# A change to a kernel

A Trainium2 kernel in Tile. Each change is traced through the code before it is run; then its result is given, and at the end why.

## The inputs

From the reference program:

~~~python
D_MODEL = 1024
BATCH = 1
SEQ = 1024
DEPTH = 1
CHUNK = 64
D_MIX = D_MODEL
HEAD_DIM = 64
SGU_WIDTH = D_MIX // 4
SGU_HEADS = SGU_WIDTH // HEAD_DIM
SGU_BLOCK = 128
S5_WIDTH = D_MIX // 4
S5_GROUP = 16
S5_N_GROUPS = S5_WIDTH // S5_GROUP
S5_STATE = 64
S5_DT_MIN = 0.001
S5_DT_MAX = 0.1
ATTN_WIDTH = D_MIX // 2
ATTN_HEADS = ATTN_WIDTH // HEAD_DIM
BAND_CHUNKS = 9
BAND = BAND_CHUNKS * CHUNK
MAX_REL = 256
IN_COLS = 2 * SGU_WIDTH + S5_WIDTH + 3 * ATTN_WIDTH
OUT_NORM_GROUP = 64
N_EXPERT_GROUPS = 4
EXPERTS_PER_GROUP = 4
N_EXPERTS = N_EXPERT_GROUPS * EXPERTS_PER_GROUP
TOP_K = 2
D_EXPERT = D_MODEL // 4
EPS = 1e-6
NEG_INF = -1e30
kernel_name = "hybrid_chunk_causal_parallel_heads_hmoe"
~~~

The reference program's inputs, by name, type and shape:

~~~text
x: float32 [1, 1024, 1024]
norm_mix: float32 [1, 1024]
w_in: float32 [1, 1024, 2304]
sgu_norm: float32 [1, 256]
sgu_w: float32 [1, 4, 128, 128]
sgu_b: float32 [1, 4, 128]
s5_lambda_re: float32 [1, 16, 64]
s5_lambda_im: float32 [1, 16, 64]
s5_log_dt: float32 [1, 16]
s5_b_re: float32 [1, 16, 64, 16]
s5_b_im: float32 [1, 16, 64, 16]
s5_c_re: float32 [1, 16, 16, 64]
s5_c_im: float32 [1, 16, 16, 64]
s5_d: float32 [1, 256]
s5_glu_w: float32 [1, 256, 256]
s5_glu_b: float32 [1, 256]
q_norm: float32 [1, 64]
k_norm: float32 [1, 64]
rel_bias: float32 [1, 8, 513]
out_norm: float32 [1, 1024]
w_out: float32 [1, 1024, 1024]
norm_ffn: float32 [1, 1024]
router_group_w: float32 [1, 1024, 4]
router_group_b: float32 [1, 4]
router_expert_w: float32 [1, 4, 1024, 4]
router_expert_b: float32 [1, 4, 4]
w_gate: float32 [1, 16, 1024, 256]
w_up: float32 [1, 16, 1024, 256]
w_down: float32 [1, 16, 256, 1024]
~~~

## The kernel

This version passes the check below.

~~~python
import concourse.bass as bass
import concourse.tile as tile
from concourse import mybir
F32 = mybir.dt.float32
F32R = mybir.dt.float32r
BF = mybir.dt.bfloat16
I32 = mybir.dt.int32
AF = mybir.ActivationFunctionType
OP = mybir.AluOpType
AX = mybir.AxisListType
PSUM = bass.MemoryType.PSUM
DRAM = bass.MemoryType.DRAM
S = 1024
D = 1024
KD = 8
NT = 8
NH = 8
NG = 16
NE = 16
EPS = 1e-6
BIG = 1e30
MAGIC_I = 1597463007.0
RND = 12582912.0
SLOTS = 40
def trunk(tc, A, dbg=None, upto="all"):
    nc = tc.nc
    pe, dve, act, pool, sp = nc.tensor, nc.vector, nc.scalar, nc.gpsimd, nc.sync
    stack = []
    def enter(cm):
        stack.append(cm)
        return cm.__enter__()
    consts = enter(tc.tile_pool(name="consts", bufs=1))
    slots = enter(tc.tile_pool(name="slots", bufs=SLOTS))
    raws = enter(tc.tile_pool(name="raws", bufs=4))
    small = enter(tc.tile_pool(name="small", bufs=4))
    work = enter(tc.tile_pool(name="work", bufs=2))
    psum = enter(tc.tile_pool(name="psum", bufs=1, space=PSUM))
    dram = enter(tc.tile_pool(name="dram", bufs=1, space=DRAM))
    def const(name, shape, dt=F32):
        return consts.tile(shape, dt, name=name)
    def slot(name, shape, dt=F32):
        return slots.tile(shape, dt, name=name, tag="slot")
    def raw(name, shape):
        return raws.tile(shape, F32, name=name, tag="raw")
    def big(name, shape, dt=F32):
        return psum.tile(shape, dt, name=name, tag="big", bufs=3)
    def acc(name, shape, dt=F32):
        return psum.tile(shape, dt, name=name, tag="acc", bufs=2)
    def bc(ap, shape):
        return ap.to_broadcast(shape)
    def dump(name, view):
        if dbg is not None and name in dbg:
            sp.dma_start(dbg[name], view)
    side = []
    def tick(n=1):
        while n and side:
            try:
                next(side[0])
                n -= 1
            except StopIteration:
                side.pop(0)
    def f32(ap):
        return ap.bitcast(F32)
    def rsqrt(out, ss, n, mean):
        p = out.shape[0]
        h = small.tile([128, 16], F32, name="rq_h", tag="rq_h")
        a = small.tile([128, 16], F32, name="rq_a", tag="rq_a")
        y = small.tile([128, 16], F32, name="rq_y", tag="rq_y")
        h, a, y = h[:p, :n], a[:p, :n], y[:p, :n]
        dve.tensor_scalar(h, ss, mean, EPS, op0=OP.mult, op1=OP.add)
        dve.tensor_scalar(y.bitcast(I32), h.bitcast(I32), -0.5, MAGIC_I, op0=OP.mult, op1=OP.add)
        for it in range(3):
            dve.scalar_tensor_tensor(a, y, -0.5, h, op0=OP.mult, op1=OP.mult)
            dve.tensor_tensor(a, a, y, op=OP.mult)
            dve.scalar_tensor_tensor(out if it == 2 else y, a, 1.5, y, op0=OP.add, op1=OP.mult)
    def split(hi, lo, src, eng_lo=None):
        act.activation(hi, src, AF.Copy)
        (eng_lo or dve).tensor_tensor(lo, src, f32(hi), op=OP.subtract)
    def mm3(out, ah, al, bh, bl, first, last):
        pe.matmul(out, ah, bh, start=first, stop=False)
        pe.matmul(out, ah, bl, start=False, stop=False)
        pe.matmul(out, al, bh, start=False, stop=last)
    x = A["x"].rearrange("b s d -> (b s) d")
    xt = {}
    def load_x(tb):
        t = slot("xt", [128, D])
        sp.dma_start(t, x[tb * 128:(tb + 1) * 128, :])
        return t
    iot = const("iot", [128, 128], I32)
    pool.iota(iot, pattern=[[1, 128]], base=0, channel_multiplier=-1)
    ident = const("ident", [128, 128])
    dve.tensor_scalar(ident, iot, 0.0, None, op0=OP.is_equal)
    def junk():
        return work.tile([128, D], BF, name="junk", tag="w2")
    def bcast_row(name, src, n):
        t = slot(name, [128, n])
        act.dma_start(t, bass.AP(tensor=src.tensor, offset=src.offset, ap=[[0, 128], [1, n]]))
        return t
    gmix = bcast_row("gmix", A["norm_mix"], D)
    hT = [slot(f"hTh{k}", [128, S], F32R) for k in range(KD)]
    lT = [slot(f"hTl{k}", [128, S], F32R) for k in range(KD)]
    w_in = A["w_in"]
    def load_w(c0, n):
        his, los = [], []
        per = 1024 // n
        for r in range(KD // per):
            rw = raw("rw", [128, per, n])
            sp.dma_start(rw, w_in[r * per * 128:(r + 1) * per * 128, c0:c0 + n]
                         .rearrange("(k p) c -> p k c", p=128))
            h = slot("wh", [128, per, n], F32R)
            l = slot("wl", [128, per, n], F32R)
            split(h, l, rw)
            his += [h[:, i] for i in range(per)]
            los += [l[:, i] for i in range(per)]
        return his, los
    def proj(out, sel, w):
        his, los = w
        for k in range(KD):
            mm3(out, hT[k][:, sel], lT[k][:, sel], his[k], los[k], k == 0, k == KD - 1)
    gz = []
    def sgu_proj(tb):
        a = acc("pj", [128, 512])
        proj(a, slice(tb * 128, (tb + 1) * 128), W["sgu"])
        if tb % 2 == 0:
            gz.append(slot("gz", [128, 2, 512]))
        act.activation(gz[tb // 2][:, tb % 2], a, AF.Gelu_apprx_tanh)
    W = {}
    for pr in range(4):
        xs = [load_x(2 * pr), load_x(2 * pr + 1)]
        ss = small.tile([128, 2], F32, name="ssx")
        rs = small.tile([128, 2], F32, name="rsx")
        for q in range(2):
            act.activation(junk(), xs[q], AF.Square, accum_out=ss[:, q:q + 1])
        rsqrt(rs, ss, 2, 1.0 / D)
        xn = []
        for q in range(2):
            t = slot("xn", [128, D])
            dve.scalar_tensor_tensor(t, xs[q], rs[:, q:q + 1], gmix, op0=OP.mult, op1=OP.mult)
            xn.append(t)
        for kq in range(2):
            p = big("hTp", [128, 4, 256])
            for q in range(2):
                for k in range(4):
                    kk = 4 * kq + k
                    pe.transpose(p[:, k, q * 128:(q + 1) * 128], xn[q][:, kk * 128:(kk + 1) * 128], ident)
            for k in range(4):
                kk = 4 * kq + k
                sl = slice(pr * 256, (pr + 1) * 256)
                split(hT[kk][:, sl], lT[kk][:, sl], p[:, k])
        if pr == 0:
            W["sgu"] = load_w(0, 512)
        sgu_proj(2 * pr)
        sgu_proj(2 * pr + 1)
    gsgu = bcast_row("gsgu", A["sgu_norm"], 256)
    sgb = const("sgb", [128, 4])
    act.dma_start(sgb, A["sgu_bT"])
    wsr = slot("wsr", [128, 2, 4, 128])
    act.dma_start(wsr[:, 0], A["sgu_wT"])
    pool.memset(wsr[64:128, 0, :, 0:64], 0.0)
    wsh = slot("wsh", [128, 2, 4, 128], F32R)
    split(wsh[:, 0], wsh[:, 1], wsr[:, 0])
    oa = []
    def sgu():
        for tq in range(2):
            gq_ = gz[2 * tq:2 * tq + 2]
            sv = small.tile([128, 4], F32, name="sv")
            rv = small.tile([128, 4], F32, name="rv")
            vn = slot("vn", [128, 4, 256])
            vh = slot("vh", [128, 4, 256], F32R)
            vl = slot("vl", [128, 4, 256], F32R)
            for t in range(4):
                g = gq_[t // 2][:, t % 2, 256:512]
                dve.tensor_tensor_reduce(out=vn[:, t], in0=g, in1=g, scale=1.0, scalar=0.0, op0=OP.mult, op1=OP.add,
                                         accum_out=sv[:, t:t + 1])
            rsqrt(rv, sv, 4, 1.0 / 256)
            for t in range(4):
                dve.scalar_tensor_tensor(vn[:, t], gq_[t // 2][:, t % 2, 256:512], rv[:, t:t + 1], gsgu,
                                         op0=OP.mult, op1=OP.mult)
            split(vh, vl, vn)
            yield
            p = big("sgup", [128, 4, 4, 64])
            for h in range(4):
                hs = slice(h * 64, (h + 1) * 64)
                mm3(p[:, h], wsh[:, 0, h], wsh[:, 1, h], vh[:, :, hs], vl[:, :, hs], True, True)
            o = slot("oa", [128, 4, 256])
            for h in range(4):
                hs = slice(h * 64, (h + 1) * 64)
                for t in range(2):
                    dve.scalar_tensor_tensor(o[:, 2 * t:2 * t + 2, hs], p[:, h, 2 * t:2 * t + 2], sgb[:, h:h + 1],
                                             gq_[t][:, :, hs], op0=OP.add, op1=OP.mult)
            yield
            if dbg is not None and "o_a" in dbg:
                sp.dma_start(dbg["o_a"].rearrange("(t p) c -> p t c", p=128)[:, 4 * tq:4 * tq + 4], o)
            sq = slot("sqa", [128, 16, 64])
            of = o.rearrange("p t (g c) -> p (t g) c", c=64)
            act.activation(sq, of, AF.Square)
            so = small.tile([128, 16], F32, name="so")
            ro = small.tile([128, 16], F32, name="ro")
            dve.tensor_reduce(so, sq, axis=AX.X, op=OP.add)
            rsqrt(ro, so, 16, 1.0 / 64)
            dve.tensor_tensor(of, of, bc(ro[:, :, None], [128, 16, 64]), op=OP.mult)
            oa.append(o)
            yield
    side.append(sgu())
    W["s5"] = load_w(512, 256)
    z5 = [slot(f"z5_{i}", [128, 8, 8, 16]) for i in range(2)]
    for j in range(8):
        a = acc("pj", [128, 256])
        proj(a, slice(j, S, 8), W["s5"])
        for i in range(2):
            act.activation(z5[i][:, :, 7 - j, :], a[:, i * 128:(i + 1) * 128].rearrange("p (g h) -> p g h", g=8), AF.Copy)
        tick()
    carve = {"t": slot("s5c", [128, 1024]), "o": 0}
    def tmp(shape, p=128):
        n = 1
        for q in shape[1:]:
            n *= q
        o = carve["o"]
        carve["o"] = o + n
        assert o + n <= 1024
        v = carve["t"][0:p, o:o + n]
        if len(shape) == 3:
            v = v.rearrange("p (a b) -> p a b", a=shape[1])
        if len(shape) == 4:
            v = v.rearrange("p (a b c) -> p a b c", a=shape[1], b=shape[2])
        return v
    lam = const("lam", [128, 2, NG])
    act.dma_start(lam, A["lam2"])
    ldt = const("ldt", [128, NG])
    act.dma_start(ldt, bass.AP(tensor=A["log_dt"].tensor, offset=A["log_dt"].offset, ap=[[0, 128], [1, NG]]))
    bc_in = slot("bc_in", [128, 4, NG, 16])
    act.dma_start(bc_in, A["bc2"])
    d5 = const("d5", [16, NG])
    act.dma_start(d5, A["s5_dT"])
    dt = const("dt5", [128, NG])
    act.activation(dt, ldt, AF.Exp)
    th = const("th5", [128, NG])
    dve.tensor_tensor(th, lam[:, 1], dt, op=OP.mult)
    lr = const("lr5", [128, NG])
    dve.tensor_tensor(lr, lam[:, 0], dt, op=OP.mult)
    I2PI_H = 0.159149169921875
    I2PI_L = 0.15915494309189535 - I2PI_H
    thh = const("thh", [128, NG], F32R)
    dve.tensor_copy(thh, th)
    thl = const("thl", [128, NG])
    dve.tensor_tensor(thl, th, f32(thh), op=OP.subtract)
    tA = const("tA", [128, NG])
    dve.tensor_scalar(tA, f32(thh), I2PI_H, None, op0=OP.mult)
    tB = const("tB", [128, NG])
    dve.tensor_scalar(tB, th, I2PI_L, None, op0=OP.mult)
    dve.scalar_tensor_tensor(tB, thl, I2PI_H, tB, op0=OP.mult, op1=OP.add)
    tH = const("tH", [128, NG], F32R)
    dve.tensor_copy(tH, tA)
    tL = const("tL", [128, NG])
    dve.tensor_tensor(tL, tA, f32(tH), op=OP.subtract)
    dve.tensor_tensor(tL, tL, tB, op=OP.add)
    kio = const("kio", [128, 9])
    pool.iota(kio, pattern=[[1, 9]], base=0, channel_multiplier=0, allow_small_or_imprecise_dtypes=True)
    cio = const("cio", [128, 24])
    pool.iota(cio[:, 0:8], pattern=[[128, 8]], base=0, channel_multiplier=0, allow_small_or_imprecise_dtypes=True)
    pool.iota(cio[:, 8:24], pattern=[[8, 16]], base=0, channel_multiplier=0, allow_small_or_imprecise_dtypes=True)
    SC = 6.283185
    def angles(eng, cs, mul, g0, ng, n, t1, t2):
        sh = [128, ng, n]
        m = bc(mul[:, None, :], sh)
        eng.tensor_tensor(t1, bc(f32(tH)[:, g0:g0 + ng, None], sh), m, op=OP.mult)
        eng.tensor_scalar(t2, t1, RND, RND, op0=OP.add, op1=OP.subtract)
        eng.tensor_tensor(t1, t1, t2, op=OP.subtract)
        eng.tensor_tensor(t2, bc(tL[:, g0:g0 + ng, None], sh), m, op=OP.mult)
        eng.tensor_tensor(t1, t1, t2, op=OP.add)
        eng.tensor_scalar(t2, t1, RND, RND, op0=OP.add, op1=OP.subtract)
        eng.tensor_tensor(cs[:, 1], t1, t2, op=OP.subtract)
        eng.tensor_scalar(t1, cs[:, 1], 0.25, None, op0=OP.add)
        eng.tensor_scalar(t2, t1, RND, RND, op0=OP.add, op1=OP.subtract)
        eng.tensor_tensor(cs[:, 0], t1, t2, op=OP.subtract)
        act.activation(cs, cs, AF.Sin, scale=SC)
    ak = const("ak", [128, 2, NG, 9])
    o_rot = carve["o"]
    at1 = tmp([128, NG, 9])
    at2 = tmp([128, NG, 9])
    angles(dve, ak, kio, 0, NG, 9, at1, at2)
    carve["o"] = o_rot
    rot = const("rot", [128, 2, NG, 24])
    ct1 = tmp([128, NG, 24])
    ct2 = tmp([128, NG, 24])
    angles(dve, rot, cio, 0, NG, 24, ct1, ct2)
    carve["o"] = o_rot
    rad = const("rad", [128, NG])
    mag = tmp([128, NG, 9])
    dve.tensor_tensor(mag, bc(lr[:, :, None], [128, NG, 9]), bc(kio[:, None, :], [128, NG, 9]), op=OP.mult)
    act.activation(mag, mag, AF.Exp)
    dve.tensor_copy(rad, mag[:, :, 8])
    for q in range(2):
        dve.tensor_tensor(ak[:, q], ak[:, q], mag, op=OP.mult)
    akr, aki = ak[:, 0], ak[:, 1]
    kap = const("kap", [128, 2, NG])
    den = tmp([128, NG])
    nr = tmp([128, NG])
    t0 = tmp([128, NG])
    dve.tensor_tensor(den, lam[:, 0], lam[:, 0], op=OP.mult)
    dve.tensor_tensor(t0, lam[:, 1], lam[:, 1], op=OP.mult)
    dve.tensor_tensor(den, den, t0, op=OP.add)
    dve.reciprocal(den, den)
    dve.tensor_scalar(nr, akr[:, :, 1], -1.0, None, op0=OP.add)
    dve.tensor_tensor(kap[:, 0], nr, lam[:, 0], op=OP.mult)
    dve.tensor_tensor(t0, aki[:, :, 1], lam[:, 1], op=OP.mult)
    dve.tensor_tensor(kap[:, 0], kap[:, 0], t0, op=OP.add)
    dve.tensor_tensor(kap[:, 1], aki[:, :, 1], lam[:, 0], op=OP.mult)
    dve.tensor_tensor(t0, nr, lam[:, 1], op=OP.mult)
    dve.tensor_tensor(kap[:, 1], kap[:, 1], t0, op=OP.subtract)
    for q in range(2):
        dve.tensor_tensor(kap[:, q], kap[:, q], den, op=OP.mult)
    sgn = const("sgn", [128, 1])
    dve.memset(sgn[0:64], -1.0)
    dve.memset(sgn[64:128], 1.0)
    nsgn = const("nsgn", [128, 1])
    dve.tensor_scalar(nsgn, sgn, -1.0, None, op0=OP.mult)
    bcm = slot("bcm", [128, 4, NG, 16])
    bx, by = bc_in[:, 0], bc_in[:, 1]
    sh = [128, NG, 16]
    kr_b, ki_b = bc(kap[:, 0, :, None], sh), bc(kap[:, 1, :, None], sh)
    kt = tmp([128, NG, 16])
    kis = const("kis", [128, 1, NG])
    dve.tensor_scalar(kis[:, 0], kap[:, 1], sgn, None, op0=OP.mult)
    dve.tensor_tensor(bcm[:, 0], kr_b, bx, op=OP.mult)
    dve.tensor_tensor(kt, bc(kis[:, 0, :, None], sh), by, op=OP.mult)
    dve.tensor_tensor(bcm[:, 0], bcm[:, 0], kt, op=OP.add)
    dve.tensor_tensor(bcm[:, 1], kr_b, by, op=OP.mult)
    dve.tensor_scalar(bcm[:, 1], bcm[:, 1], sgn, None, op0=OP.mult)
    dve.tensor_tensor(kt, ki_b, bx, op=OP.mult)
    dve.tensor_tensor(bcm[:, 1], bcm[:, 1], kt, op=OP.subtract)
    dve.tensor_scalar(bcm[:, 2], bc_in[:, 2], nsgn, None, op0=OP.mult)
    dve.tensor_scalar(bcm[:, 3], bc_in[:, 3], -1.0, None, op0=OP.mult)
    P1, P2, P3, P4 = (bcm[:, i] for i in range(4))
    lagd = dram.tile([NG, 16, 15 * 16], F32, name="lagd")
    carve["t"], carve["o"] = slot("s5d", [128, 1024]), 0
    lags = tmp([128, NG, 16])
    zer = tmp([128, 2, 112])
    dve.memset(zer, 0.0)
    lt = lagd[:]
    sp.dma_start(bass.AP(tensor=lt.tensor, offset=lt.offset, ap=[[480, 128], [240, 2], [1, 112]]), zer)
    dg = tmp([16, NG, 16], 16)
    dve.tensor_tensor(dg, bc(d5[:, :, None], [16, NG, 16]), bc(ident[0:16, None, 0:16], [16, NG, 16]), op=OP.mult)
    glub = const("glub", [128, 256])
    act.dma_start(glub, bass.AP(tensor=A["glu_b"].tensor, offset=A["glu_b"].offset, ap=[[0, 128], [1, 256]]))
    y5 = [slot(f"y5_{i}", [128, 8, 128]) for i in range(2)]
    u5 = [slot(f"u5_{i}", [128, 8, 128]) for i in range(2)]
    def s5():
        for h in range(2):
            p = big("s5u", [128, 8, 128])
            for g in range(8):
                pe.transpose(p[:, g, :], z5[h][:, g].rearrange("p j h -> p (j h)"), ident)
            act.activation(u5[h], p, AF.Copy)
        yield
        sh = [128, 4, 8, 16]
        for b in range(4):
            g0 = 4 * b
            t = slot("w1t", [128, 2, 4, 8, 16])
            dve.tensor_tensor(t[:, 0], bc(akr[:, g0:g0 + 4, 0:8, None], sh), bc(P1[:, g0:g0 + 4, None, :], sh), op=OP.mult)
            pool.tensor_tensor(t[:, 1], bc(aki[:, g0:g0 + 4, 0:8, None], sh), bc(P2[:, g0:g0 + 4, None, :], sh), op=OP.mult)
            dve.tensor_tensor(t[:, 0], t[:, 0], t[:, 1], op=OP.add)
            p = big("s5a", [128, 2, 4, 128])
            for g in range(4):
                wg = t[:, 0, g].rearrange("p k h -> p (k h)")
                pe.matmul(p[:, 0, g, 0:16], wg, P3[:, g0 + g, :], start=True, stop=True)
                pe.transpose(p[:, 1, g, :], wg, ident)
            act.activation(lags[:, g0:g0 + 4, :], p[:, 0, :, 0:16], AF.Copy)
            w = slot("w1", [128, 2, 4, 128])
            act.activation(w[:, 0], p[:, 1], AF.Copy)
            act.activation(w[:, 1, :, 0:64], p[:, 1, :, 64:128], AF.Copy)
            act.activation(w[:, 1, :, 64:128], p[:, 1, :, 0:64], AF.Copy, scale=-1.0)
            dve.tensor_tensor(lags[0:16, g0:g0 + 4], lags[0:16, g0:g0 + 4], dg[:, g0:g0 + 4], op=OP.add)
            for l in range(8):
                sp.dma_start(bass.AP(tensor=lt.tensor, offset=lt.offset + g0 * 3840 + (7 + l) * 16,
                                     ap=[[240, 16], [3840, 4], [1, 16]]), lags[16 * l:16 * l + 16, g0:g0 + 4])
            yield
            cs = slot("cs", [128, 2, 4, 8, 16])
            tt = slot("cst", [128, 2, 4, 8, 16])
            gs = slice(g0, g0 + 4)
            cA, sA = (bc(rot[:, q, gs, 0:8, None], sh) for q in range(2))
            cB, sB = (bc(rot[:, q, gs, None, 8:24], sh) for q in range(2))
            pool.tensor_tensor(cs[:, 0], cA, cB, op=OP.mult)
            pool.tensor_tensor(tt[:, 0], sA, sB, op=OP.mult)
            pool.tensor_tensor(cs[:, 0], cs[:, 0], tt[:, 0], op=OP.subtract)
            pool.tensor_tensor(cs[:, 1], sA, cB, op=OP.mult)
            pool.tensor_tensor(tt[:, 1], cA, sB, op=OP.mult)
            pool.tensor_tensor(cs[:, 1], cs[:, 1], tt[:, 1], op=OP.add)
            cs = cs.rearrange("p q g a b -> p q g (a b)")
            yield
            v = big("s5v", [128, 2, 4, 128])
            for g in range(4):
                for q in range(2):
                    pe.matmul(v[:, q, g, :], w[:, q, g, :], u5[b // 2][:, (g0 + g) % 8, :], start=True, stop=True)
            zz = slot("zz", [128, 2, 4, 128])
            dve.tensor_tensor(zz, v, cs, op=OP.mult)
            dve.tensor_tensor(zz[:, 0], zz[:, 0], zz[:, 1], op=OP.add)
            for g in range(4):
                dve.tensor_tensor_scan(zz[:, 1, g, :], bc(rad[:, g0 + g:g0 + g + 1], [128, 128]), zz[:, 0, g, :], 0.0,
                                       op0=OP.mult, op1=OP.add)
            f = slot("f5", [128, 2, 4, 128])
            pool.memset(f[:, :, :, 0:1], 0.0)
            for q in range(2):
                (dve if q else pool).tensor_tensor(f[:, q, :, 1:], cs[:, q, :, 0:127], zz[:, 1, :, 0:127], op=OP.mult)
            yield
            w2 = slot("w2", [128, 2, 4, 8, 16])
            ar, ai = bc(akr[:, g0:g0 + 4, 1:9, None], sh), bc(aki[:, g0:g0 + 4, 1:9, None], sh)
            p3, p4 = bc(P3[:, g0:g0 + 4, None, :], sh), bc(P4[:, g0:g0 + 4, None, :], sh)
            dve.tensor_tensor(w2[:, 0], ar, p3, op=OP.mult)
            pool.tensor_tensor(w2[:, 1], ai, p4, op=OP.mult)
            dve.tensor_tensor(w2[:, 0], w2[:, 0], w2[:, 1], op=OP.add)
            dve.tensor_copy(w2[0:64, 1], w2[64:128, 0])
            dve.tensor_scalar(w2[64:128, 1], w2[0:64, 0], -1.0, None, op0=OP.mult)
            tp = slot("tp5", [128, 4, 128])
            for jr in range(8):
                sp.dma_start(tp[16 * jr:16 * jr + 16], bass.AP(tensor=lt.tensor, offset=lt.offset + g0 * 3840 + jr * 16,
                                                               ap=[[240, 16], [3840, 4], [1, 128]]))
            yield
            py = big("s5y", [128, 4, 8, 16])
            for g in range(4):
                o = py[:, g].rearrange("p i h -> p (i h)")
                for q in range(2):
                    pe.matmul(o, f[:, q, g, :], w2[:, q, g].rearrange("p i h -> p (i h)"), start=(q == 0), stop=False)
                pe.matmul(o, u5[b // 2][:, (g0 + g) % 8, :], tp[:, g, :], start=False, stop=True)
            yo = y5[b // 2][:, :, (b % 2) * 64:(b % 2) * 64 + 64].rearrange("p i (g h) -> p g i h", g=4)
            act.activation(yo, py, AF.Gelu_apprx_tanh)
            yield
        gluw = slot("gluw", [128, 2, 256])
        act.dma_start(gluw, A["glu_w"].rearrange("(k p) n -> p k n", p=128))
        for iq in range(2):
            p = big("yTp", [128, 4, 2, 128])
            for i in range(4):
                for h in range(2):
                    pe.transpose(p[:, i, h, :], y5[h][:, 4 * iq + i, :], ident)
            yT = slot("yT", [128, 4, 2, 128])
            act.activation(yT, p, AF.Copy)
            yield
            a = big("glu", [128, 4, 256])
            for i in range(4):
                for h in range(2):
                    pe.matmul(a[:, i, :], yT[:, i, h, :], gluw[:, h, :], start=(h == 0), stop=(h == 1))
            sg = slot("sg5", [128, 4, 256])
            dve.tensor_tensor(sg, a, bc(glub[:, None, :], [128, 4, 256]), op=OP.add)
            act.activation(sg, sg, AF.Sigmoid)
            for h in range(2):
                pool.tensor_tensor(y5[h][:, 4 * iq:4 * iq + 4, :], y5[h][:, 4 * iq:4 * iq + 4, :],
                                   sg[:, :, h * 128:(h + 1) * 128], op=OP.mult)
            yield
        if dbg is not None and "o_b" in dbg:
            for h in range(2):
                sp.dma_start(dbg["o_b"].rearrange("(c i) n -> c i n", i=8)[:, :, h * 128:(h + 1) * 128], y5[h])
        for h in range(2):
            sq = slot("sq5", [128, 8, 2, 64])
            yv = y5[h].rearrange("p i (g c) -> p i g c", g=2)
            act.activation(sq, yv, AF.Square)
            s5s = small.tile([128, 8, 2], F32, name="s5s")
            r5s = small.tile([128, 8, 2], F32, name="r5s")
            dve.tensor_reduce(s5s, sq, axis=AX.X, op=OP.add)
            rsqrt(r5s.rearrange("p a b -> p (a b)"), s5s.rearrange("p a b -> p (a b)"), 16, 1.0 / 64)
            pool.tensor_tensor(yv, yv, bc(r5s[:, :, :, None], [128, 8, 2, 64]), op=OP.mult)
            yield
    side.append(s5())
    def qk_proj(name, w):
        out = []
        for tb in range(NT):
            a = acc("pj", [128, 512])
            proj(a, slice(tb * 128, (tb + 1) * 128), w)
            if tb % 2 == 0:
                out.append(slot(name, [128, 2, 512]))
                s16 = small.tile([128, 2, 8], F32, name="s16")
                r16 = small.tile([128, 2, 8], F32, name="r16")
            act.activation(out[-1][:, tb % 2], a, AF.Copy)
            sq = work.tile([128, 512], F32, name="sqk", tag="w2")
            act.activation(sq, a, AF.Square)
            dve.tensor_reduce(s16[:, tb % 2], sq.rearrange("p (h c) -> p h c", c=64), axis=AX.X, op=OP.add)
            if tb % 2 == 1:
                rsqrt(r16.rearrange("p a b -> p (a b)"), s16.rearrange("p a b -> p (a b)"), 16, 1.0 / 64)
                ov = out[-1].rearrange("p t (h c) -> p t h c", c=64)
                dve.tensor_tensor(ov, ov, bc(r16[:, :, :, None], [128, 2, 8, 64]), op=OP.mult)
            tick(3 if name == "kt" else 1)
        return out
    W["k"] = load_w(1280, 512)
    kt_ = qk_proj("kt", W["k"])
    W["q"] = load_w(768, 512)
    qt_ = qk_proj("qt", W["q"])
    W["v"] = load_w(1792, 512)
    vt = []
    for tb in range(NT):
        a = acc("pj", [128, 512])
        proj(a, slice(tb * 128, (tb + 1) * 128), W["v"])
        if tb % 2 == 0:
            vt.append(slot("vt", [128, 2, 512]))
        act.activation(vt[-1][:, tb % 2], a, AF.Copy)
        tick()
    tick(100)
    gqk = const("gqk", [128, 2])
    act.dma_start(gqk, A["qk2"])
    gq = const("gq", [128, 1])
    dve.tensor_scalar(gq, gqk[:, 0:1], -(64 ** -0.5), None, op0=OP.mult)
    gk = gqk[:, 1:2]
    bd = dram.tile([NH, 128, 767], F32, name="bd")
    bv = bd[:]
    rb = A["relx"]
    sp.dma_start(bv, bass.AP(tensor=rb.tensor, offset=rb.offset, ap=[[767, NH], [0, 128], [1, 767]]))
    nbias = []
    for h in range(NH):
        t = slot("nbias", [128, 640])
        sp.dma_start(t, bass.AP(tensor=bv.tensor, offset=bv.offset + h * 128 * 767 + 127, ap=[[766, 128], [1, 640]]))
        pool.tensor_scalar(t, t, -1.0, None, op0=OP.mult)
        pool.memset(t[0:64, 576:640], BIG)
        pool.memset(t[64:128, 0:64], BIG)
        nbias.append(t)
    kh, kl, q2s, oc = {}, {}, {}, []
    def kq_T(i):
        pb = big("pkq", [128, 2, 4, 128])
        pk, pq = pb[:, 0], pb[:, 1]
        for p_ in range(4):
            pe.transpose(pk[:, p_], kt_[i // 2][:, i % 2, p_ * 128:(p_ + 1) * 128], ident)
        for p_ in range(4):
            pe.transpose(pq[:, p_], qt_[i // 2][:, i % 2, p_ * 128:(p_ + 1) * 128], ident)
        kp, ks = i // 2, slice((i % 2) * 128, (i % 2) * 128 + 128)
        if i % 2 == 0:
            for hq in range(2):
                kh[hq, kp] = slot("kh", [128, 4, 256], F32R)
            kl[kp] = slot("kl", [128, 4, 256], F32R)
        q2 = slot("q2", [128, 8, 128], F32R)
        for r in range(2):
            rows, other = slice(64 * r, 64 * r + 64), slice(64 - 64 * r, 128 - 64 * r)
            act.activation(q2[rows, r:8:2], pq[rows], AF.Copy, scale=gq[rows])
            dve.scalar_tensor_tensor(q2[other, r:8:2], pq[rows], gq[rows], f32(q2[rows, r:8:2]),
                                     op0=OP.mult, op1=OP.subtract)
            for hq in range(2):
                src = pk[rows, 2 * hq:2 * hq + 2]
                hi = kh[hq, kp][rows, r:4:2, ks]
                act.activation(hi, src, AF.Copy, scale=gk[rows])
                pool.tensor_copy(kh[hq, kp][other, r:4:2, ks], f32(hi))
                dve.scalar_tensor_tensor(kl[kp][rows, 2 * hq:2 * hq + 2, ks], src, gk[rows], f32(hi),
                                         op0=OP.mult, op1=OP.subtract)
        q2s[i] = q2
    def scores(i, h):
        j0 = max(0, i - 4)
        n = (i - j0 + 1) * 128
        base = (j0 // 2) * 256
        r = h % 2
        rows = slice(64 * r, 64 * r + 64)
        ps = big("ps", [128, 1024])
        for kp in range(j0 // 2, i // 2 + 1):
            c0, c1 = max(kp * 256, j0 * 128), min(kp * 256 + 256, (i + 1) * 128)
            o = ps[:, c0 - base:c1 - base]
            ks = slice(c0 - kp * 256, c1 - kp * 256)
            pe.matmul(o, q2s[i][:, h], kh[h // 4, kp][:, h % 4, ks], start=True, stop=False)
            pe.matmul(o, q2s[i][rows, h], kl[kp][rows, h // 2, ks], start=False, stop=True)
        off = j0 * 128 - base
        st = slot("st", [128, 640])
        mn = small.tile([128, 1], F32, name="mn")
        dve.tensor_tensor_reduce(out=st[:, :n], in0=ps[:, off:off + n], in1=nbias[h][:, 640 - n:],
                                 scale=1.0, scalar=3e38, op0=OP.add, op1=OP.min, accum_out=mn)
        act.activation(st[:, :n], st[:, :n], AF.Exp, scale=-1.0, bias=mn, accum_out=ols[i][:, h:h + 1])
        return st, ps
    ols, pos = {}, {}
    def weighted(i, h, st, ps):
        j0 = max(0, i - 4)
        nb = i - j0 + 1
        hh, h4 = h // 4, h % 4
        pp = ps[:, 0:640].rearrange("p (b q) -> p b q", b=5)
        for b in range(nb):
            pe.transpose(pp[:, b], st[:, b * 128:(b + 1) * 128], ident)
        pt = slot("pt", [128, 5, 128])
        act.activation(pt[:, :nb], pp[:, :nb], AF.Copy)
        if h4 == 0:
            pos[0] = acc("po", [64, 4, 128])
        po = pos[0]
        for b in range(nb):
            tb = j0 + b
            pe.matmul(po[:, h4], vt[tb // 2][:, tb % 2, h * 64:h * 64 + 64], pt[:, b], start=(b == 0),
                      stop=(b == nb - 1))
        if h4 == 3:
            oT = work.tile([64, 4, 128], F32, name="ocT", tag="w2")
            act.activation(oT, po, AF.Copy)
            p2 = acc("po2", [128, 4, 64])
            for q in range(4):
                pe.transpose(p2[:, q], oT[:, q], ident[0:64, 0:64])
            rl = small.tile([128, 4], F32, name="rl")
            dve.reciprocal(rl, ols[i][:, 4 * hh:4 * hh + 4])
            dve.tensor_tensor(oc[i // 2][:, i % 2, hh * 256:hh * 256 + 256].rearrange("p (h c) -> p h c", c=64), p2,
                              bc(rl[:, :, None], [128, 4, 64]), op=OP.mult)
    kq_T(0)
    pend = []
    for i in range(NT):
        if i % 2 == 0:
            oc.append(slot("oc", [128, 2, 512]))
        ols[i] = small.tile([128, 8], F32, name="ol")
        for h in range(NH):
            pend.append((i, h) + scores(i, h))
            if len(pend) > 2:
                weighted(*pend.pop(0))
            if h == 4 and i + 1 < NT:
                kq_T(i + 1)
    while pend:
        weighted(*pend.pop(0))
    if dbg is not None and "o_c" in dbg:
        for q in range(4):
            sp.dma_start(dbg["o_c"].rearrange("(t p) c -> p t c", p=128)[:, 2 * q:2 * q + 2], oc[q])
    gffn = bcast_row("gffn", A["norm_ffn"], D)
    gout = const("gout", [128, 2, KD])
    act.dma_start(gout, A["gT"])
    wr = slot("wr", [128, KD, 20])
    act.dma_start(wr, A["w_router"].rearrange("(k p) n -> p k n", p=128))
    dve.tensor_tensor(wr, wr, bc(gout[:, 1, :, None], [128, KD, 20]), op=OP.mult)
    br = const("br", [128, 20])
    act.dma_start(br, bass.AP(tensor=A["b_router"].tensor, offset=A["b_router"].offset, ap=[[0, 128], [1, 20]]))
    woh, wol = [], []
    for k in range(KD):
        rw = raw("rwo", [128, D])
        sp.dma_start(rw, A["w_out"][k * 128:(k + 1) * 128, :])
        h = slot("woh", [128, D], F32R)
        l = slot("wol", [128, D], F32R)
        act.activation(h, rw, AF.Copy, scale=gout[:, 0, k:k + 1])
        dve.scalar_tensor_tensor(l, rw, gout[:, 0, k:k + 1], f32(h), op0=OP.mult, op1=OP.subtract)
        woh.append(h)
        wol.append(l)
    oTb = []
    for h in range(2):
        p = big("oTbp", [128, 8, 128])
        for i in range(8):
            pe.transpose(p[:, i, :], y5[h][:, i, :], ident)
        oh = slot(f"oTbh{h}", [128, S], F32R)
        ol = slot(f"oTbl{h}", [128, S], F32R)
        split(oh.rearrange("p (c i) -> p i c", i=8), ol.rearrange("p (c i) -> p i c", i=8), p)
        oTb.append((oh, ol))
    out = A["out"]
    h2d = dram.tile([S, D], F32, name="h2d")
    lg = const("lg", [128, NT, 20])
    def o_pre(tb):
        oct_ = oc[tb // 2][:, tb % 2]
        sq = work.tile([128, 512], F32, name="sqc", tag="w2")
        act.activation(sq, oct_, AF.Square)
        s8 = small.tile([128, 8], F32, name="s8")
        r8 = small.tile([128, 8], F32, name="r8")
        dve.tensor_reduce(s8, sq.rearrange("p (h c) -> p h c", c=64), axis=AX.X, op=OP.add)
        rsqrt(r8, s8, 8, 1.0 / 64)
        ov = oct_.rearrange("p (h c) -> p h c", c=64)
        dve.tensor_tensor(ov, ov, bc(r8[:, :, None], [128, 8, 64]), op=OP.mult)
        p = big("oTp", [128, 6, 128])
        for k in range(6):
            src = oa[tb // 4][:, tb % 4, k * 128:(k + 1) * 128] if k < 2 else oct_[:, (k - 2) * 128:(k - 1) * 128]
            pe.transpose(p[:, k], src, ident)
        oh = slot("oTh", [128, 6, 128], F32R)
        ol_ = slot("oTl", [128, 6, 128], F32R)
        split(oh, ol_, p)
        return oh, ol_
    def o_mm(tb, oh, ol_):
        xr = load_x(tb)
        x2 = slot("x2", [128, D])
        tsl = slice(tb * 128, (tb + 1) * 128)
        for nb in range(2):
            ns = slice(nb * 512, nb * 512 + 512)
            a = acc("pj", [128, 512])
            for k in range(KD):
                if k in (2, 3):
                    ah, al = oTb[k - 2][0][:, tsl], oTb[k - 2][1][:, tsl]
                else:
                    kk = k if k < 2 else k - 2
                    ah, al = oh[:, kk], ol_[:, kk]
                mm3(a, ah, al, woh[k][:, ns], wol[k][:, ns], k == 0, k == KD - 1)
            dve.tensor_tensor(x2[:, ns], a, xr[:, ns], op=OP.add)
        return x2
    def o_post(tb, x2):
        tsl = slice(tb * 128, (tb + 1) * 128)
        sp.dma_start(out[tsl, :], x2)
        if dbg is not None and "x2" in dbg:
            sp.dma_start(dbg["x2"][tsl, :], x2)
        p = big("x2p", [128, KD, 128])
        x2T = slot("x2T", [128, KD, 128])
        for q in range(2):
            for k in range(4 * q, 4 * q + 4):
                pe.transpose(p[:, k], x2[:, k * 128:(k + 1) * 128], ident)
            act.activation(x2T[:, 4 * q:4 * q + 4], p[:, 4 * q:4 * q + 4], AF.Copy)
        s1 = small.tile([128, 1], F32, name="s1")
        r1 = small.tile([128, 1], F32, name="r1")
        act.activation(junk(), x2, AF.Square, accum_out=s1)
        rsqrt(r1, s1, 1, 1.0 / D)
        a = big("lgp", [128, 512])
        for k in range(KD):
            pe.matmul(a[0:20, 0:128], wr[:, k], x2T[:, k], start=(k == 0), stop=(k == KD - 1))
        ls = small.tile([20, 128], F32, name="ls", bufs=2)
        dve.tensor_copy(ls, a[0:20, 0:128])
        pe.transpose(a[:, 256:276], ls, ident[0:20, 0:20])
        dve.scalar_tensor_tensor(lg[:, tb], a[:, 256:276], r1, br, op0=OP.mult, op1=OP.add)
        h2 = slot("h2", [128, D])
        dve.scalar_tensor_tensor(h2, x2, r1, gffn, op0=OP.mult, op1=OP.mult)
        sp.dma_start(h2d[tsl, :], h2)
    pre, post = o_pre(0), None
    for tb in range(NT):
        nxt = o_pre(tb + 1) if tb + 1 < NT else None
        x2 = o_mm(tb, *pre)
        if post:
            o_post(*post)
        pre, post = nxt, (tb, x2)
    o_post(*post)
    carve["t"], carve["o"] = slot("rtc", [128, 1024]), 0
    def rt(name, shape, dt=F32):
        n = 1
        for q in shape[1:]:
            n *= q
        if dt == F32 and n >= 32 and carve["o"] + n <= 1024:
            return tmp(shape)
        return consts.tile(shape, dt, name=name)
    gl, el = lg[:, :, 0:4], lg[:, :, 4:20].rearrange("p t (g e) -> p t g e", g=4)
    w4 = rt("w4", [128, 4])
    for j in range(4):
        pool.memset(w4[:, j:j + 1], float(4 - j))
    s3 = [128, NT, 4]
    w4b = bc(w4[:, None, :], s3)
    def first(oh, val, top, m):
        dve.tensor_tensor(oh, val, bc(top[:, :, None], s3), op=OP.is_equal)
        dve.tensor_tensor(oh, oh, w4b, op=OP.mult)
        dve.tensor_reduce(m, oh, axis=AX.X, op=OP.max)
        dve.tensor_tensor(oh, oh, bc(m[:, :, None], s3), op=OP.is_equal)
    m1 = rt("m1", [128, NT])
    gm = rt("gm", [128, NT])
    ohg = rt("ohg", s3)
    ge = rt("ge", s3)
    pg = rt("pg", [128, NT])
    dve.tensor_reduce(gm, gl, axis=AX.X, op=OP.max)
    first(ohg, gl, gm, m1)
    dve.tensor_tensor(ge, gl, bc(gm[:, :, None], s3), op=OP.subtract)
    act.activation(ge, ge, AF.Exp)
    dve.tensor_reduce(pg, ge, axis=AX.X, op=OP.add)
    dve.reciprocal(pg, pg)
    s4 = [128, NT, 4, 4]
    elm = rt("elm", s4)
    els = rt("els", s3)
    dve.tensor_tensor(elm, el, bc(ohg[:, :, :, None], s4), op=OP.mult)
    dve.tensor_tensor(elm[:, :, 0:2], elm[:, :, 0:2], elm[:, :, 2:4], op=OP.add)
    dve.tensor_tensor(els, elm[:, :, 0], elm[:, :, 1], op=OP.add)
    em1 = rt("em1", [128, NT])
    em2 = rt("em2", [128, NT])
    oh1 = rt("oh1", s3)
    oh2 = rt("oh2", s3)
    dve.tensor_reduce(em1, els, axis=AX.X, op=OP.max)
    first(oh1, els, em1, m1)
    dve.scalar_tensor_tensor(els, oh1, -BIG, els, op0=OP.mult, op1=OP.add)
    dve.tensor_reduce(em2, els, axis=AX.X, op=OP.max)
    first(oh2, els, em2, m1)
    w1 = rt("w1r", [128, NT])
    w2 = rt("w2r", [128, NT])
    dve.tensor_tensor(w2, em2, em1, op=OP.subtract)
    act.activation(w2, w2, AF.Exp)
    dve.tensor_scalar(w1, w2, 1.0, None, op0=OP.add)
    dve.reciprocal(w1, w1)
    dve.tensor_tensor(w1, w1, pg, op=OP.mult)
    dve.tensor_tensor(w2, w2, w1, op=OP.mult)
    sele = rt("sele", s3)
    gte = rt("gte", s3)
    dve.tensor_tensor(sele, oh1, oh2, op=OP.add)
    dve.tensor_tensor(oh1, oh1, bc(w1[:, :, None], s3), op=OP.mult)
    dve.tensor_tensor(oh2, oh2, bc(w2[:, :, None], s3), op=OP.mult)
    dve.tensor_tensor(gte, oh1, oh2, op=OP.add)
    sel = rt("sel", [128, NT, NE], BF)
    gat = rt("gat", [128, NT, NE])
    ohgb = bc(ohg[:, :, :, None], s4)
    dve.tensor_tensor(sel.rearrange("p t (g e) -> p t g e", g=4), bc(sele[:, :, None, :], s4), ohgb, op=OP.mult)
    dve.tensor_tensor(gat.rearrange("p t (g e) -> p t g e", g=4), bc(gte[:, :, None, :], s4), ohgb, op=OP.mult)
    meta = rt("meta", [128, NT, NE, 6], BF)
    tio = rt("tio", [128, NT])
    pool.iota(tio, pattern=[[128, NT]], base=0, channel_multiplier=0, allow_small_or_imprecise_dtypes=True)
    pio = rt("pio", [128, 1])
    pool.iota(pio, pattern=[[0, 1]], base=0, channel_multiplier=1, allow_small_or_imprecise_dtypes=True)
    s5_ = [128, NT, NE]
    pool.tensor_copy(meta[:, :, :, 0], bc(tio[:, :, None], s5_))
    pool.tensor_copy(meta[:, :, :, 1], bc(pio[:, None, :], s5_))
    gr = rt("gr", [128, NT, NE])
    tri = rt("tri", [128, 128], BF)
    dve.tensor_scalar(tri, iot, 0.0, None, op0=OP.is_gt)
    ones = rt("ones", [128, 128], BF)
    pool.memset(ones, 1.0)
    rkp = acc("rkp", [128, NT, NE])
    rkf = rkp.rearrange("p t e -> p (t e)")
    sf = sel.rearrange("p t e -> p (t e)")
    cnp = acc("cnp", [128, NE])
    pe.matmul(rkf, tri, sf, start=True, stop=False)
    for s_ in range(1, NT):
        pe.matmul(rkf[:, s_ * NE:], ones, sf[:, :(NT - s_) * NE], start=False, stop=(s_ == NT - 1))
    for t in range(NT):
        pe.matmul(cnp, ones, sel[:, t], start=(t == 0), stop=(t == NT - 1))
    tix = rt("tix", [128, NT])
    pool.iota(tix, pattern=[[128, NT]], base=0, channel_multiplier=1, allow_small_or_imprecise_dtypes=True)
    cnf = rt("cnf", [128, NE])
    dve.tensor_copy(cnf, cnp)
    rk = rt("rk", [128, NT, NE])
    dve.tensor_tensor(rk, bc(tix[:, :, None], s5_), bc(cnf[:, None, :], s5_), op=OP.add)
    dve.tensor_tensor(rk, rk, rkp, op=OP.subtract)
    dve.tensor_tensor(gr, rkp, rk, op=OP.subtract)
    dve.tensor_tensor(gr, gr, sel, op=OP.mult)
    dve.tensor_tensor(rk, rk, gr, op=OP.add)
    dve.tensor_copy(meta[:, :, :, 2], gat)
    dve.tensor_tensor(gr, gat, meta[:, :, :, 2], op=OP.subtract)
    dve.tensor_copy(meta[:, :, :, 3], gr)
    dve.tensor_tensor(gr, gr, meta[:, :, :, 3], op=OP.subtract)
    dve.tensor_copy(meta[:, :, :, 4], gr)
    cnt = rt("cnt", [128, NE], I32)
    dve.tensor_copy(cnt, cnf)
    sio = rt("sio", [128, 128])
    pool.iota(sio, pattern=[[1, 128]], base=0, channel_multiplier=0, allow_small_or_imprecise_dtypes=True)
    wg, wu, wd = A["w_gate"], A["w_up"], A["w_down"]
    def fetch(e):
        rw, rd = [], []
        for q in range(2):
            for w in (wg, wu):
                t = raw("rwg", [128, 4, 256])
                sp.dma_start(t, w[e].rearrange("(p k) c -> p k c", k=8)[:, 4 * q:4 * q + 4, :])
                rw.append(t)
        for r in range(2):
            t = slot("rwd", [128, D])
            sp.dma_start(t, wd[e, r * 128:(r + 1) * 128, :])
            rd.append(t)
        return rw, rd
    def prep(rw, rd):
        gh, gl_, dh, dl = [], [], [], []
        n = 0
        for q in range(2):
            hl = [(slot("gh", [128, 2, 512], F32R), slot("gl", [128, 2, 512], F32R)) for r in range(2)]
            for m in range(2):
                for r in range(2):
                    cs_ = slice(m * 256, (m + 1) * 256)
                    split(hl[r][0][:, :, cs_], hl[r][1][:, :, cs_], rw[2 * q + m][:, 2 * r:2 * r + 2],
                          pool if n in (1, 5) else dve)
                    n += 1
            for h, l in hl:
                gh += [h[:, 0], h[:, 1]]
                gl_ += [l[:, 0], l[:, 1]]
        for t in rd:
            h = slot("dh", [128, D], F32R)
            l = slot("dl", [128, D], F32R)
            split(h, l, t)
            dh.append(h)
            dl.append(l)
        return gh, gl_, dh, dl
    def tokens(e, rke):
        oh = work.tile([128, NT, 128], BF, name="ohs", tag="ohs")
        dve.tensor_tensor(oh, bc(sio[:, None, :], [128, NT, 128]), bc(rke, [128, NT, 128]), op=OP.is_equal)
        mp = acc("mp", [128, 5])
        for t in range(NT):
            pe.matmul(mp, oh[:, t], meta[:, t, e, 0:5], start=(t == 0), stop=(t == NT - 1))
        mt = small.tile([128, 8], F32, name="mt", bufs=5)
        dve.tensor_copy(mt[:, 0:5], mp)
        ix = small.tile([128, 1], I32, name="ix", bufs=5)
        dve.tensor_tensor(ix, mt[:, 0:1], mt[:, 1:2], op=OP.add)
        dve.tensor_tensor(mt[:, 6:7], mt[:, 2:3], mt[:, 3:4], op=OP.add)
        dve.tensor_tensor(mt[:, 6:7], mt[:, 6:7], mt[:, 4:5], op=OP.add)
        hg = slot("hg", [128, D])
        pool.indirect_dma_start(out=hg, out_offset=None, in_=h2d[:, :],
                                in_offset=bass.IndirectOffsetOnAxis(ap=ix[:, 0:1], axis=0))
        return mt, ix, hg
    def rows_T(hg):
        p = big("hgp", [128, KD, 128])
        th_ = slot("hgh", [128, KD, 128], F32R)
        tl_ = slot("hgl", [128, KD, 128], F32R)
        for q in range(2):
            ks = slice(4 * q, 4 * q + 4)
            for k in range(4 * q, 4 * q + 4):
                pe.transpose(p[:, k], hg[:, k:D:8], ident)
            split(th_[:, ks], tl_[:, ks], p[:, ks])
        return th_, tl_
    def gate_up(w, th_, tl_):
        a = acc("gup", [128, 512])
        for k in range(KD):
            mm3(a, th_[:, k], tl_[:, k], w[0][k], w[1][k], k == 0, k == KD - 1)
        return a
    def act_T(a, mt):
        sg = work.tile([128, 2, 256], F32, name="sg", tag="w2")
        act.activation(sg[:, 0], a[:, 0:256], AF.Silu)
        dve.scalar_tensor_tensor(sg[:, 1], a[:, 256:512], mt[:, 6:7], sg[:, 0], op0=OP.mult, op1=OP.mult)
        p2 = acc("hp", [128, 2, 128])
        for r in range(2):
            pe.transpose(p2[:, r], sg[:, 1, r * 128:(r + 1) * 128], ident)
        hh = work.tile([128, 2, 2, 128], F32R, name="hh", tag="hh")
        split(hh[:, 0], hh[:, 1], p2)
        return hh
    def down(w, hh, ix):
        py = big("yp", [128, 2, 512])
        y = slot("y", [128, D])
        for nb in range(2):
            ns = slice(nb * 512, nb * 512 + 512)
            for r in range(2):
                mm3(py[:, nb], hh[:, 0, r], hh[:, 1, r], w[2][r][:, ns], w[3][r][:, ns], r == 0, r == 1)
        act.activation(y[:, 0:512], py[:, 0], AF.Copy)
        dve.tensor_copy(y[:, 512:1024], py[:, 1])
        pool.indirect_dma_start(out=out[:, :], out_offset=bass.IndirectOffsetOnAxis(ap=ix[:, 0:1], axis=0),
                                in_=y, in_offset=None, compute_op=OP.add)
    def whole(w, tk, hT_=None):
        th_, tl_ = hT_ or rows_T(tk[2])
        down(w, act_T(gate_up(w, th_, tl_), tk[0]), tk[1])
    order = [4 * (i % 4) + i // 4 for i in range(NE)]
    re_ = {}
    def rank_from(e, k):
        t = small.tile([128, NT, 1], F32, name="re_", bufs=3)
        dve.tensor_scalar(t, rk[:, :, e:e + 1], -128.0 * k, None, op0=OP.add)
        return t
    W = {0: prep(*fetch(order[0]))}
    R = {1: fetch(order[1])}
    T0 = {0: tokens(order[0], rk[:, :, order[0]:order[0] + 1])}
    H0 = {0: rows_T(T0[0][2])}
    T0[1] = tokens(order[1], rk[:, :, order[1]:order[1] + 1])
    re_[0] = rank_from(order[0], 1)
    T1 = {0: tokens(order[0], re_[0])}
    for n, e in enumerate(order):
        more = n + 1 < NE
        a = gate_up(W[n], *H0[n])
        if more:
            H0[n + 1] = rows_T(T0[n + 1][2])
        hh = act_T(a, T0[n][0])
        if n + 2 < NE:
            e2 = order[n + 2]
            T0[n + 2] = tokens(e2, rk[:, :, e2:e2 + 1])
        if more:
            re_[n + 1] = rank_from(order[n + 1], 1)
            T1[n + 1] = tokens(order[n + 1], re_[n + 1])
        down(W[n], hh, T0[n][1])
        if more:
            W[n + 1] = prep(*R.pop(n + 1))
        if n + 2 < NE:
            R[n + 2] = fetch(order[n + 2])
        v = nc.values_load(cnt[0:1, e:e + 1], min_val=0, max_val=S)
        with tc.If(v > 128):
            whole(W[n], T1[n])
            with tc.If(v > 256):
                with tc.For_i(256, v, 128):
                    dve.tensor_scalar(re_[n], re_[n], -128.0, None, op0=OP.add)
                    whole(W[n], tokens(e, re_[n]))
        del W[n], T0[n], T1[n], H0[n]
    return stack
def layout(inputs):
    import numpy as np
    i = {k: np.asarray(v) for k, v in inputs.items()}
    f = np.ascontiguousarray
    o = {"x": i["x"], "norm_mix": i["norm_mix"][0], "w_in": i["w_in"][0]}
    lr, li = i["s5_lambda_re"][0].T, i["s5_lambda_im"][0].T
    o["lam2"] = np.stack([np.concatenate([lr, lr]), np.concatenate([li, li])], 1)
    br, bi = (i[n][0].transpose(1, 0, 2) for n in ("s5_b_re", "s5_b_im"))
    cr, ci = (i[n][0].transpose(2, 0, 1) for n in ("s5_c_re", "s5_c_im"))
    o["bc2"] = np.stack([np.concatenate(p) for p in ((br, bi), (bi, br), (cr, ci), (ci, cr))], 1)
    o["log_dt"] = i["s5_log_dt"][0]
    o["s5_dT"] = i["s5_d"][0].reshape(16, 16).T
    o["glu_w"] = i["s5_glu_w"][0]
    o["glu_b"] = i["s5_glu_b"][0]
    o["sgu_norm"] = i["sgu_norm"][0]
    o["sgu_bT"] = i["sgu_b"][0].T
    o["sgu_wT"] = i["sgu_w"][0].transpose(2, 0, 1)
    o["qk2"] = np.stack([np.concatenate([i[n][0]] * 2) for n in ("q_norm", "k_norm")], 1)
    o["norm_ffn"] = i["norm_ffn"][0]
    o["gT"] = np.stack([i[n][0].reshape(8, 128).T for n in ("out_norm", "norm_ffn")], 1)
    o["w_out"] = i["w_out"][0]
    o["w_router"] = np.concatenate([i["router_group_w"][0], i["router_expert_w"][0].transpose(1, 0, 2).reshape(D, 16)], 1)
    o["b_router"] = np.concatenate([i["router_group_b"][0], i["router_expert_b"][0].reshape(16)])
    for n in ("w_gate", "w_up", "w_down"):
        o[n] = i[n][0]
    rb = i["rel_bias"][0]
    o["relx"] = np.concatenate([np.repeat(rb[:, 512:], 639 - 255, axis=1), rb[:, 129:512][:, ::-1]], axis=1)
    return {k: f(v) for k, v in o.items()}
def kernel(**inputs):
    import concourse.bacc as bacc
    from concourse.bass_utils import run_bass_kernel_spmd
    nc = bacc.Bacc("TRN2", target_bir_lowering=False, num_devices=1)
    arrays, A = {}, {}
    for name, a in layout(inputs).items():
        arrays[f"in_{name}"] = a
        A[name] = nc.dram_tensor(f"in_{name}", a.shape, mybir.dt.from_np(a.dtype), kind="ExternalInput").ap()
    A["out"] = nc.dram_tensor("out_0", (S, D), F32, kind="ExternalOutput").ap()
    with tile.TileContext(nc) as tc:
        for cm in reversed(trunk(tc, A)):
            cm.__exit__(None, None, None)
    r = run_bass_kernel_spmd(nc, [arrays], core_ids=[0])
    return r.results[0]["out_0"].reshape(1, S, D)
~~~

## The check

Each version is built for the chip and then run in the instruction-level simulator with its race detector on. The run must end, and the outputs must be finite and agree with the reference within bounds. A version can fail by a data race, a semaphore race, a deadlock, NaN or inf, wrong values, a read of memory that it has not written, or a refusal by the build. The simulator fills memory that was never written with NaN and refuses most reads of bytes that still belong to an earlier tile. Tile gives a tile its slot at its first write; tiles of one tag take their slots in the order in which the code first writes them, while other ready work may be reordered; a deadlock over slots is found when the kernel is built.

## Change 1, to the kernel above

~~~diff
--- before.py
+++ after.py
@@ -21,7 +21,9 @@
 BIG = 1e30
 MAGIC_I = 1597463007.0
 RND = 12582912.0
-SLOTS = 40
+SLOTS = 32
+FARS = 8
+FAR = {"z5_0", "z5_1", "kt", "vt", "y", "hg", "w1t", "w1", "cs", "cst", "zz", "f5", "w2", "tp5", "yT", "sg5", "sq5", "gluw", "x2", "h2"}
 def trunk(tc, A, dbg=None, upto="all"):
     nc = tc.nc
     pe, dve, act, pool, sp = nc.tensor, nc.vector, nc.scalar, nc.gpsimd, nc.sync
@@ -30,7 +32,7 @@
         stack.append(cm)
         return cm.__enter__()
     consts = enter(tc.tile_pool(name="consts", bufs=1))
-    slots = enter(tc.tile_pool(name="slots", bufs=SLOTS))
+    slots = enter(tc.tile_pool(name="slots", bufs=1))
     raws = enter(tc.tile_pool(name="raws", bufs=4))
     small = enter(tc.tile_pool(name="small", bufs=4))
     work = enter(tc.tile_pool(name="work", bufs=2))
@@ -39,7 +41,7 @@
     def const(name, shape, dt=F32):
         return consts.tile(shape, dt, name=name)
     def slot(name, shape, dt=F32):
-        return slots.tile(shape, dt, name=name, tag="slot")
+        return slots.tile(shape, dt, name=name, tag="far" if name in FAR else "slot", bufs=FARS if name in FAR else SLOTS)
     def raw(name, shape):
         return raws.tile(shape, F32, name=name, tag="raw")
     def big(name, shape, dt=F32):
@@ -815,27 +817,30 @@
             sp.dma_start(t, wd[e, r * 128:(r + 1) * 128, :])
             rd.append(t)
         return rw, rd
-    def prep(rw, rd):
-        gh, gl_, dh, dl = [], [], [], []
+    LO = {1: pool, 3: pool, 6: pool}
+    def prep_gu(rw):
+        gh, gl_ = [], []
         n = 0
         for q in range(2):
             hl = [(slot("gh", [128, 2, 512], F32R), slot("gl", [128, 2, 512], F32R)) for r in range(2)]
             for m in range(2):
                 for r in range(2):
                     cs_ = slice(m * 256, (m + 1) * 256)
-                    split(hl[r][0][:, :, cs_], hl[r][1][:, :, cs_], rw[2 * q + m][:, 2 * r:2 * r + 2],
-                          pool if n in (1, 5) else dve)
+                    split(hl[r][0][:, :, cs_], hl[r][1][:, :, cs_], rw[2 * q + m][:, 2 * r:2 * r + 2], LO.get(n))
                     n += 1
             for h, l in hl:
                 gh += [h[:, 0], h[:, 1]]
                 gl_ += [l[:, 0], l[:, 1]]
+        return gh, gl_
+    def prep_d(rd):
+        dh, dl = [], []
         for t in rd:
             h = slot("dh", [128, D], F32R)
             l = slot("dl", [128, D], F32R)
             split(h, l, t)
             dh.append(h)
             dl.append(l)
-        return gh, gl_, dh, dl
+        return dh, dl
     def tokens(e, rke):
         oh = work.tile([128, NT, 128], BF, name="ohs", tag="ohs")
         dve.tensor_tensor(oh, bc(sio[:, None, :], [128, NT, 128]), bc(rke, [128, NT, 128]), op=OP.is_equal)
@@ -897,8 +902,9 @@
         t = small.tile([128, NT, 1], F32, name="re_", bufs=3)
         dve.tensor_scalar(t, rk[:, :, e:e + 1], -128.0 * k, None, op0=OP.add)
         return t
-    W = {0: prep(*fetch(order[0]))}
-    R = {1: fetch(order[1])}
+    R = {0: fetch(order[0])}
+    W = {0: prep_gu(R[0][0]) + prep_d(R[0][1])}
+    R[1] = fetch(order[1])
     T0 = {0: tokens(order[0], rk[:, :, order[0]:order[0] + 1])}
     H0 = {0: rows_T(T0[0][2])}
     T0[1] = tokens(order[1], rk[:, :, order[1]:order[1] + 1])
@@ -906,19 +912,20 @@
     T1 = {0: tokens(order[0], re_[0])}
     for n, e in enumerate(order):
         more = n + 1 < NE
+        if more:
+            W[n + 1] = prep_gu(R[n + 1][0])
         a = gate_up(W[n], *H0[n])
+        hh = act_T(a, T0[n][0])
         if more:
             H0[n + 1] = rows_T(T0[n + 1][2])
-        hh = act_T(a, T0[n][0])
         if n + 2 < NE:
             e2 = order[n + 2]
             T0[n + 2] = tokens(e2, rk[:, :, e2:e2 + 1])
         if more:
             re_[n + 1] = rank_from(order[n + 1], 1)
             T1[n + 1] = tokens(order[n + 1], re_[n + 1])
+            W[n + 1] += prep_d(R.pop(n + 1)[1])
         down(W[n], hh, T0[n][1])
-        if more:
-            W[n + 1] = prep(*R.pop(n + 1))
         if n + 2 < NE:
             R[n + 2] = fetch(order[n + 2])
         v = nc.values_load(cnt[0:1, e:e + 1], min_val=0, max_val=S)
~~~

### Trace

1. The diff, hunk by hunk.
 - Constants: `SLOTS` 40 to 32, `FARS = 8`, and the name set `FAR`.
 - The `slots` pool now has `bufs=1` as its default.
 - `slot()`: tag "far" (8 bufs) for names in `FAR`, else tag "slot" (32 bufs).
 - `prep` splits into `prep_gu(rw)` (8 tiles) and `prep_d(rd)` (4 tiles). `LO` sends splits 1, 3 and 6 to GpSimd.
 - Prologue: `R[0]` is kept and `W[0]` is a tuple sum.
 - Expert loop: `prep_gu` moves ahead of `gate_up`, `act_T` ahead of `rows_T`, `prep_d` ahead of `down`.

2. Space. The largest tile of both tags is 1024 fp32 = 4096 bytes per partition (`z5_0` 8·8·16, `kt` 2·512, `x2` 1024). 32 + 8 = 40 slots, the same bytes as before. PSUM tags are untouched: 3 `big` of 4 KiB plus 2 `acc` of one bank make 8 banks.

3. Names and operands. `prep_gu` returns `(gh, gl_)` and `prep_d` returns `(dh, dl)`, so `W[0]` is a 4-tuple. `W[n + 1] += prep_d(R.pop(n + 1)[1])` completes the next one before its `down`. `gate_up` needs only `w[0]`, `w[1]`. `LO.get(n)` gives None elsewhere, and `(eng_lo or dve)` covers that. The GpSimd splits read `rw` and `f32(hi)`, both SBUF; the Trainium skill bars GpSimd only from PSUM, so the operands are legal.

4. Does `R[0]`, never popped, keep four raw buffers? Releases follow a tile's accessors, not Python references: `W["sgu"]`, `W["k"]`, `W["q"]` and `W["v"]` keep 32 tiles referenced, beside 16 of hT/lT, in a kernel that had 40 slots. `R[1] = fetch(...)` needs only the finished reads of `prep_gu(R[0][0])`.

5. Far tag, mixer. s5 has 1 + 4·5 + 4 + 2 = 27 yields; `kt` gives 24 ticks, `qt` the rest. First writes: z5_0, z5_1, kt0, w1t, w1, cs, cst, zz fill eight; f5 follows, with z5, w1t, w1 and cst already past their last reads. Middle: three kt plus w1, cs, cst is 6. Late: four kt plus cs, zz, f5, or f5, w2, tp5, or gluw, yT, sg5, is 7. vt begins after s5 ends: 4 kt + 4 vt = 8. Attention creates no other far tile. It fits.

6. Slot tag, first phases. At `pr` = 3: gmix, 16 hT/lT, 8 sgu weights and 3 gz make 28. Two xt give 30, xn0 31, xt0 goes, xn1 again 31. SGU peaks below this. At `kt`: 16 + oa 2 + bcm + s5d + three of u5 and y5 = 23, plus 8 weights = 31. At `qt`: bcm, s5d and u5 ended with step 21, so 16 + 2 + y5 2 + 8 + 4 qt = 32. At `W["v"]`: 20 + 4 + 8 = 32. Exactly full, not over.

7. Attention, worst trip `i` = 5, after `kq_T(6)` at `h == 4`. Live: oa 2, y5 2, qt[3] 1, nbias 8, kh/kl of kp 0..3 at three each less kh[0,0] = 11 (j0 = 1 still needs kp 0, but kh[0,0] serves only heads 0 to 3), q2 of 5 and 6, oc 3. That is 29. `pend` holds st(5,3) and st(5,4): 31.

8. Next in code, `scores(5,5)` first writes st(5,5): a 32nd tile, which fits. Deadlock after it? After its `Exp`, st(5,3) is read only by `pe.transpose(pp[:, b], st[...], ident)`, whose destination is the already held `ps`. Those transposes need no new slot and nothing from st(5,5), so they are ready work and may run first. After them st(5,3) is released.

9. Then pt(5,3) needs a slot, with 29 + st(5,4) + st(5,5) = 31 held. The transposes of st(5,4) likewise target its own `ps` and are ready. Strict code order on TensorE would put the `po` matmuls of (5,3), which need pt, before them, but pt(5,3) takes the 32nd slot without them, so this step does not rely on reordering. Tile fixes the order of first writes within a tag; these transposes make no first write of a new tile. pt(5,3) fits. Its copy frees ps(5,3) for `scores(5,6)`, and its matmuls free pt for st(5,6). The same exchange carries heads 6 and 7, then kp 0 ends and its last two slots return. No cycle is formed, though the margin is zero.

10. Output phase. gffn, wr, woh/wol 16, oa 2, oc 4, oTb 4 = 28. `o_pre(0)` and `o_pre(1)` add four: 32. oc[0] ends with `o_pre(1)`'s transposes, so `load_x` makes 27 + 4 + 1 = 32. At `tb` = 1: 27 + 4 + 1 = 32 again. `x2T` comes after the old oTh/oTl and xt are gone: 30. Later oc and oa[0] shrink it. Far holds at most two x2 and one h2.

11. Expert loop, slot tag. Start: rtc 1, W[n] 12, R[n+1] rwd 2, H0[n] 2 = 17. `prep_gu` gives 25. `H0[n+1]` replaces H0[n]. `prep_d` gives 29, then 27 as rwd ends. `fetch(n+2)` gives 29; `rows_T` inside the `If` gives 31. The `For_i` body's two come after the first `whole`'s: 31. At n = 15 no next weights exist. Far: T0[n+2], T1[n], T1[n+1], `y` and the loop's `hg` make 5.

12. Expert loop, other tags. raw: `prep_gu(R[n + 1][0])` reads four before `fetch(n+2)` rewrites them. `acc`: `gup`, `hp`, then `mp`, two at most at once. ix, 5 bufs: T0[n], T0[n+1], T0[n+2], T1[n], T1[n+1], exactly five until `down`. `hh` has two buffers and one is held across `rows_T`. The arithmetic of each split is unchanged, and the scatter order into `out` stays `down`, then `whole`.

13. Weighing. Data, operands and dependencies are preserved, with Tile placing the waits. The riskiest new first write is st(5,5) against 32 slots; it is the 32nd, and `pe.transpose(pp[:, b], st[:, b * 128:(b + 1) * 128], ident)` then releases older st tiles. If a failure comes, it should be a slot deadlock at build there. The expected result is a pass.

Verdict before the run: it passes the check (chance of passing: 72 in 100).

### Result

The version deadlocked.

~~~text
DeadlockException: Deadlock detected!
Tile re__6237 (needed by I-6238, InstTensorScalarPtr from kernel.py::903) is waiting for a slot of tag 're_' (without tag= or offset=, a tile's tag is its name) of pool 'small' (bufs=3); all of that tag's slots are held by re__5436, re__5553, re__5895.
Tile rwg_5945 (needed by I-5946, InstDMACopy from kernel.py::813) is waiting for a slot of tag 'raw' of pool 'raws' (bufs=4); all of that tag's slots are held by rwg_5603, rwg_5605, rwg_5607, rwg_5609.
Tile hgh_5631 (needed by I-5629, BassTileConditionalBlock from kernel.py::932) is waiting for a slot of tag 'slot' of pool 'slots' (bufs=32); only 29 of that tag's slots are held (by dh_5359, dh_5363, dh_5576, dh_5580, dl_5360, dl_5364, dl_5577, dl_5581, gh_5335, gh_5337, gh_5347, gh_5349, gh_5459, gh_5461, gh_5471, gh_5473, gl_5336, gl_5338, gl_5348, gl_5350, gl_5460, gl_5462, gl_5472, gl_5474, hgh_5518, hgl_5519, rtc_5228, rwd_5611, rwd_5613), but this control-flow block can't start until as many are free as its body uses.
If the tiles on a line above must be live at the same time, raise bufs= for their tag or give some of them another tag.
  line 977, in kernel: with tile.TileContext(nc) as tc:
~~~

## Trying a fix

The slot line carries the fault: tag 'slot' has 32 buffers, 29 are held, and the first trip's `tc.If(v > 128)` block cannot start. The held tiles are 24 weight tiles of two experts, `hgh` and `hgl` of `H0[1]`, `rtc`, and two `rwd` of `R[2]`. The body creates `hgh`/`hgl` in the outer `whole` and again in the `For_i`: four, so 33. Step 11 counted two. Change 1's `SLOTS = 32` and its earlier weight tiles set this off. The `re_` and `raw` lines, likely consequences, name tiles that later-trip work would free. The repair must take one long-lived tile off the tag. `rtc` in `FAR` does that without more memory, and unlike a later `fetch` keeps the prefetch ahead of the block.

~~~diff
--- before.py
+++ after.py
@@ -24,5 +24,5 @@
 SLOTS = 32
 FARS = 8
-FAR = {"z5_0", "z5_1", "kt", "vt", "y", "hg", "w1t", "w1", "cs", "cst", "zz", "f5", "w2", "tp5", "yT", "sg5", "sq5", "gluw", "x2", "h2"}
+FAR = {"z5_0", "z5_1", "kt", "vt", "y", "hg", "w1t", "w1", "cs", "cst", "zz", "f5", "w2", "tp5", "yT", "sg5", "sq5", "gluw", "x2", "h2", "rtc"}
 def trunk(tc, A, dbg=None, upto="all"):
     nc = tc.nc
~~~

Tag 'slot' holds 28 at the block and its body adds four: 32 of 32. Tag 'far' holds `rtc` and the `hg` tiles of `T0[n+2]`, `T1[n]` and `T1[n+1]`; the body adds `y`, `hg` and `y`, making seven of eight. Total space stays at 40 tiles, and the attention phase is untouched because `rtc` comes later. The remaining risk is the zero margin on 'slot' and a second fault hidden behind this one. Chance of passing: 83 in 100.

The patched version passed the check.

The pass confirms the cause: 3 free slots were too few and 4 suffice. It cures the fault, adds no order and keeps the prefetch; it gives up one far slot, and 'slot' has no margin; the version was not run on a chip. "must take one long-lived tile off the tag" is too strong: `rwd` in `FAR` should also fit, and the message also offers a larger `bufs`, which takes more memory. "its earlier weight tiles": the old loop also held 24 at the block. "later-trip work would free": the block itself frees re__5436.

## Why change 1 failed

The deciding rule is in the message: the block "can't start until as many are free as its body uses". It prints no body count, only that the free ones are too few; the code's first writes and the pass together give that count.

Nothing frees a slot first: the old weights and `rtc` are read inside the block, and what reads `W[1]`, `H0[1]` and the fetched `rwd` in the next trip writes new tiles, whose first writes come after the block's own in their tags. In the kernel before the change, `hg` and `y` shared the tag: 32 held plus 7 in the body is 39 of 40.

On a chip. The build stops while the instructions are being ordered, so no program exists and nothing reaches a chip.

The trace in hindsight. Step 11 reached the place, and its 29 at the block is correct. It went wrong with "The `For_i` body's two come after the first `whole`'s: 31", which assumed that a block takes slots one by one and reuses them within its body. That Tile schedules an `If` as one discrete unit should have raised the question.

By the same rule, step 11's far count is short: three `hg` held plus `y`, `hg`, `y` make 6, or 7 with the `y` of `down`, still within 8. With `rtc` in the patched version it is one more, which still fits. Step 12's `ix` count omits the loop's own: four held plus one is 5, which fits.

Step 13 named `st` as the place of a likely deadlock. The message names none, and the patched version builds with that attention code and 32 slots unchanged.

To carry over. When a tag's slots are cut or split, add to the tiles held at each `tc.If` every tile of that tag first written anywhere in its body, the nested `For_i` included, without relying on reuse inside the body. A sum within `bufs` is safe from this fault. A tag whose body alone writes more tiles than it has slots is another case: in both passing versions the body writes 4 "big" tiles over 3 slots and 5 "acc" tiles over 2, so there the demand is presumably capped at `bufs` and slots are reused.
